# A change to a kernel

A Trainium2 kernel in raw Bass. Each change is traced through the code before it is run; then its result is given, and at the end why.

## The inputs

From the reference program:

~~~python
D_MODEL = 1024
BATCH = 1
SEQ = 512
DEPTH = 2
GRID_W = 64
CTX_LEN = 256
HEAD_DIM = 64
N_GROUPS = 4
MIX_WIDTH = D_MODEL
GROUP_WIDTH = MIX_WIDTH // N_GROUPS
GROUP_HEADS = GROUP_WIDTH // HEAD_DIM
Q_BLOCK = 128
ROPE_THETA = 10000.0
NORM_EPS = 1e-6
NEG_INF = -1e30
GQA_KV_HEADS = 2
MLA_Q_RANK = D_MODEL // 4
MLA_KV_RANK = D_MODEL // 8
MLA_NOPE_DIM = 64
MLA_ROPE_DIM = 32
MLA_V_DIM = GROUP_WIDTH // GROUP_HEADS
RWKV_DECAY_LORA = 64
RWKV_ICLR_LORA = 64
RWKV_GATE_LORA = 160
RWKV_GN_EPS = 64e-5
SWA_KV_HEADS = 2
WINDOW = 128
D_FF = 4 * D_MODEL
A_COLS = GROUP_WIDTH + 2 * GQA_KV_HEADS * HEAD_DIM
B_COLS = MLA_Q_RANK + MLA_KV_RANK + MLA_ROPE_DIM
C_COLS = 3 * GROUP_WIDTH + RWKV_DECAY_LORA + RWKV_ICLR_LORA + RWKV_GATE_LORA
D_COLS = GROUP_WIDTH + 2 * SWA_KV_HEADS * HEAD_DIM
IN_COLS = A_COLS + B_COLS + C_COLS + D_COLS
IN_CUTS = (A_COLS, A_COLS + B_COLS, A_COLS + B_COLS + C_COLS)
kernel_name = 'hybrid_parallel_group_flow_block'
~~~

The reference program's inputs, by name, type and shape:

~~~text
x: float32 [1, 512, 1024]
c: float32 [1, 1024]
ctx: float32 [1, 256, 1024]
c_ctx: float32 [1024]
w_mod: float32 [2, 1024, 6144]
b_mod: float32 [2, 6144]
g_pre_mix: float32 [2, 1024]
g_post_mix: float32 [2, 1024]
g_pre_mlp: float32 [2, 1024]
g_post_mlp: float32 [2, 1024]
w_in: float32 [2, 1024, 2496]
gqa_q_norm: float32 [2, 64]
gqa_k_norm: float32 [2, 64]
mla_q_norm: float32 [2, 256]
mla_kv_norm: float32 [2, 128]
mla_w_uq: float32 [2, 256, 384]
mla_w_ukv: float32 [2, 128, 512]
rwkv_mu: float32 [2, 1056]
rwkv_w0: float32 [2, 2, 256]
rwkv_w2: float32 [2, 2, 64, 256]
rwkv_a0: float32 [2, 2, 256]
rwkv_a2: float32 [2, 2, 64, 256]
rwkv_k_k: float32 [2, 2, 256]
rwkv_k_a: float32 [2, 2, 256]
rwkv_r_k: float32 [2, 4, 64]
rwkv_g2: float32 [2, 160, 256]
rwkv_ln_w: float32 [2, 256]
rwkv_ln_b: float32 [2, 256]
swa_sink: float32 [2, 4]
w_out: float32 [2, 1024, 1024]
w_mlp1: float32 [2, 1024, 4096]
w_mlp2: float32 [2, 4096, 1024]
~~~

## The kernel

This version passes the check below. Parts that the changes do not touch are left out, as marked.

~~~python
from contextlib import ExitStack
import concourse.bass as bass
from concourse import mybir
import numpy as np
ALU = mybir.AluOpType
ACT = mybir.ActivationFunctionType
AX = mybir.AxisListType
F32 = mybir.dt.float32
BF16 = mybir.dt.bfloat16
F32R = mybir.dt.float32r
ds = bass.ds
P = 128
DM = 1024
KT = DM // P
LAT = 512
CTX = 256
TOK = LAT + CTX
NBL, NBC = LAT // P, CTX // P
NB = NBL + NBC
DEPTH = 2
NZ = 20
NMOD = 48
SLOTS = 4
SLAB = 1024
FFG = 4
F_IN = NMOD // SLOTS
F_OUT = F_IN + NZ // SLOTS
F_MLP = F_OUT + KT // SLOTS
FILLS = F_MLP + 2 * FFG * KT // SLOTS
T_OUT = NZ // SLOTS
T_MLP = T_OUT + KT // SLOTS
TILES = T_MLP + 2 * FFG * KT // SLOTS
EPS = 1e-6
GN_EPS = 64e-5
DECAY = 0.6065306597126334
CH = 64
LEVELS = (2, 4, 8, 16, 32)
NEG = -1e30
A_Q, A_K, A_V, D_Q, D_K, D_V, C_Q, C_KV = 0, 2, 3, 4, 6, 7, 8, 10
R_R, R_K, R_V, R_WA, R_GL, R_MISC = 11, 13, 15, 17, 18, 19
PC = {}
# ... lines 42 to 47 left out
NPC = _at
K_ID, K_ONES, K_BD, K_ROT64, K_ROT96 = range(5)
NKF = 5
MASKS_DIR = 2 + 2 + len(LEVELS)
NKM = 2 * MASKS_DIR
W_QB, W_KB, W_VB, W_VA, W_VD = 0, 3072, 6144, 7680, 8448
W_ROPE, W_WMASK, W_UQ, W_UKV = 9472, 11520, 13056, 13824
W_P, W_PT, W_QT = 14336, 15872, 17408
W_U, W_KD, W_G, W_LN = 0, 0, 3072, 17920
W_SCR, SCR = 4608, 6144
W_W2A2, W_G2A, W_G2B, W_SMASK, W_SG, W_A, W_RN = 6400, 7424, 7680, 7936, 8704, 11776, 14848
W_ST = W_SCR + 2 * SCR
WORK = 18432
W_HI, W_LO, W_SPLIT = 0, KT * TOK, 14336
def backbone(nc, xT_d, cT_d, pcol_d, constf_d, constm_d, rope_d, wmask_d, wmod_d, win_d, wout_d, w1_d, w2_d,
             uq_d, ukv_d, w2a2_d, g2_d, ln_d, smask_d, out_d):
    with ExitStack() as ctx:
        place = {}
        def sb(name, cols, dt=F32):
            place[name] = nc.sbuf_base
            return ctx.enter_context(nc.sbuf_tensor(name, [P, cols], dt))
        def sem(name):
            return ctx.enter_context(nc.semaphore(name))
        xT = sb("xT", KT * TOK)
# ... lines 72 to 76 left out
        kf = sb("kf", NKF * P)
# ... lines 78 to 86 left out
        ps = ctx.enter_context(nc.psum_tensor("ps", [P, 4096], F32))
        xv = xT[:, :].rearrange("p (k t) -> p k t", k=KT)
# ... lines 89 to 92 left out
        ident, ones, bd = (kf[:, k * P:(k + 1) * P] for k in (K_ID, K_ONES, K_BD))
# ... lines 94 to 96 left out
        def wv(at, *dims):
            n = int(np.prod(dims))
            if len(dims) == 1:
                return work[:, at:at + n]
            if len(dims) == 2:
                return work[:, at:at + n].rearrange("p (a b) -> p a b", a=dims[0])
            return work[:, at:at + n].rearrange("p (a b c) -> p a b c", a=dims[0], b=dims[1])
# ... lines 104 to 114 left out
        def parts(name, over, at, cols):
            return nc.alloc_sbuf_tensor_at(name, [P, cols], F32R, offset=place[over] + 4 * at)
# ... lines 117 to 128 left out
        sq = zv[:, KT:2 * KT, :]
        NS, RS = 3400, 2560
        rs = ps[:, RS:RS + TOK]
        rcol = small[:, 80:80 + NB]
        AS, ASPREAD = 2900, (1024, 2048, 0, 3072, 1024)
        KS, BONUS = 3844, 3900
# ... lines 135 to 143 left out
        G = []
# ... lines 145 to 161 left out
        def mask(g, k, n=1):
            o = (g * MASKS_DIR + k) * P
            return km[:, o:o + n * P]
        s_const = sem("s_const")
        s_x = sem("s_x")
# ... lines 167 to 176 left out
        s_sq = sem("s_sq")
# ... lines 178 to 185 left out
        s_xup = sem("s_xup")
# ... lines 187 to 189 left out
        s_dve = sem("s_dve")
# ... lines 191 to 228 left out
        s_ksp = sem("s_ksp")
        s_kkn = sem("s_kkn")
        s_prep = sem("s_prep")
        s_bonin = sem("s_bonin")
        s_bonps = sem("s_bonps")
        s_bon = sem("s_bon")
        def pair(name):
            return [sem(f"{name}{g}") for g in range(2)]
# ... lines 237 to 250 left out
        def streams(l):
            return ((NBL, 0), (NBC, NBL)) if l < DEPTH - 1 else ((NBL, 0),)
        SQ = 3 * KT
        SCAN = ((NBC, NBL), (NBL, 0))
        def segs(l, mixed):
            if l == DEPTH - 1 and mixed:
                return ((0, 0, LAT),)
            return ((0, 0, LAT), (1, LAT, TOK))
        class Chain:
            def __init__(self, eng, s):
                self.eng, self.s, self.n, self.i, self.per, self.mark = eng, s, 0, None, 0, 0
            def link(self, ins):
                ins.then_inc(self.s, 1)
                self.n += 1
                if self.i is None:
                    self.eng.wait_ge(self.s, self.n)
                else:
                    self.eng.wait_ge(self.s, self.i * self.per + self.n)
            def enter(self, i, per):
                self.i, self.per, self.mark = i, per, self.n
            def leave(self, trips):
                assert self.n - self.mark == self.per, (self.n - self.mark, self.per)
                self.n = self.mark + trips * self.per
                self.i = None
        ROPES = [("kr", R_MISC)] + [(64, tile) for tile in (A_Q, A_Q + 1, A_K, D_Q, D_Q + 1, D_K)] + [("q", h) for h in range(4)]
        HEADS = [(h, h // 2, slice(64 * (h % 2), 64 * (h % 2) + 64)) for h in range(4)]
        def own_half(o, half):
            return ps[:, o:o + 512].rearrange("p (f c) -> p f c", f=2)[:, :, half * 192:half * 192 + 64]
        block = ctx.enter_context(nc.Block())
        @block.sync
        def _(sp):
            sp.dma_start(cT[:, :], cT_d).then_inc(s_const, 16)
            sp.dma_start(pcol[:, :].rearrange("p (l n) -> p l n", l=DEPTH),
                         pcol_d.rearrange("l p n -> p l n")).then_inc(s_const, 16)
            sp.dma_start(kf[:, :], constf_d).then_inc(s_const, 16)
            used = [0]
            def stream(src, first, n):
                with sp.Fori(0, n // SLOTS) as i:
                    for q in range(SLOTS):
                        sp.wait_ge(s_used[q], 1 + used[0] + i)
                        sp.dma_start(slab[:, q * SLAB:(q + 1) * SLAB],
                                     src[ds(first + i * SLOTS + q, 1), :, :].rearrange("a p n -> (a p) n")
                                     ).then_inc(s_slab[q], 16)
                used[0] += n // SLOTS
            for l in range(DEPTH):
                stream(wmod_d, l * NMOD, NMOD // 2)
                if l == 0:
                    for k in range(KT):
                        sp.dma_start(xv[:, k, :], xT_d[:, k, :]).then_inc(s_x, 16)
                stream(wmod_d, l * NMOD + NMOD // 2, NMOD // 2)
                if l == 0:
                    sp.dma_start(zT[:, 0:NKM * P], constm_d).then_inc(s_maskraw, 16)
                stream(win_d, l * NZ, NZ)
                stream(wout_d, l * KT, KT)
                with sp.Fori(0, FFG) as i:
                    for half, src in ((0, w1_d), (1, w2_d)):
                        for k in range(KT):
                            q = k % SLOTS
                            sp.wait_ge(s_used[q], 1 + i * 4 + (used[0] + 2 * half + k // SLOTS))
                            sp.dma_start(slab[:, q * SLAB:(q + 1) * SLAB],
                                         src[ds(i * KT + (l * FFG * KT + k), 1), :, :].rearrange("a p n -> (a p) n")
                                         ).then_inc(s_slab[q], 16)
                used[0] += 4 * FFG
            sp.wait_ge(s_xup, DEPTH * 2 * KT)
            sp.dma_start(out_d, xv[:, :, 0:LAT]).then_inc(s_out, 16)
            sp.wait_ge(s_out, 16)
        @block.gpsimd
        def _(pool):
# ... lines 319 to 322 left out
            def split(q, fill, tile, hi_done=None):
                src = slab[:, q * SLAB:(q + 1) * SLAB]
                if hi_done is None:
                    pool.wait_ge(s_slab[q], (fill + 1) * 16)
                    pool.wait_ge(s_tile[(q - 2) % SLOTS], tile + (2 if q >= 2 else 1))
                    pool.sem_inc(s_sawslab, 1)
                    ch.link(pool.tensor_copy(whi[q % 2], src))
                else:
                    pool.wait_ge(s_whi, hi_done)
                pool.tensor_tensor(wlo[q % 2], src, whi[q % 2], ALU.subtract).then_inc(s_used[q], 1)
            def splits(n, per, fill, tile, hi=None):
                with pool.Fori(0, n) as i:
                    ch.enter(i, per * SLOTS if hi is None else per * SLOTS // 2)
                    for j in range(per):
                        for q in range(SLOTS):
                            k = j * SLOTS + q - KT
                            done = None if hi is None or k < 0 else i * KT + (hi + k + 1)
                            split(q, i * per + (fill + j), i * per + (tile + j), done)
                    ch.leave(n)
            for l in range(DEPTH):
                pool.wait_ge(s_modT, l + 1)
                for dst, src in ((rope, rope_d), (wmask, wmask_d), (uq, uq_d[l]), (ukv, ukv_d[l])):
# ... lines 345 to 383 left out
                for n, b0 in SCAN:
                    with pool.Fori(0, n) as i:
# ... lines 386 to 396 left out
                        for g in range(2):
# ... lines 398 to 400 left out
                            ch.link(pool.tensor_tensor(
                                r["tt"], r["abr"][:, :, 0:P],
                                mask(g, 3).unsqueeze(1).to_broadcast([P, 4, P]), ALU.mult))
                            pool.tensor_tensor(r["tt"], r["tt"], ident.unsqueeze(1).to_broadcast([P, 4, P]),
                                               ALU.add).then_inc(s_tti[g], 1)
                        ch.leave(n)
# ... lines 407 to 409 left out
                splits(FFG, 4, FILLS * l + F_MLP, TILES * l + T_MLP, FFG * KT * l)
                t = TOK if l < DEPTH - 1 else LAT
                for k in range(1, KT):
                    pool.wait_ge(s_sq, SQ * l + 2 * KT + k + 1)
                    ins = pool.tensor_tensor(sq[:, 0, 0:t], sq[:, 0, 0:t], sq[:, k, 0:t], ALU.add)
                    if k < KT - 1:
                        ch.link(ins)
                ins.then_inc(s_acc, 1)
        @block.scalar
        def _(act):
            nc_ = nc.scalar
            def par(l, name, k=0):
                return pcol[:, l * NPC + PC[name] + k:l * NPC + PC[name] + k + 1]
            act.wait_ge(s_const, 48)
            nc_.activation(silu[:, :], cT[:, :], ACT.Sigmoid).then_inc(s_silu, 1)
            def squares(l, which, src):
                t = TOK if which == 0 or l < DEPTH - 1 else LAT
                for k in range(KT):
                    if which == 0 and l == 0:
                        act.wait_ge(s_x, 16 * KT)
                    elif which == 0:
                        act.wait_ge(s_xup, 16 * l - 8 + k + 1)
                    elif which == 2:
                        act.wait_ge(s_xup, 16 * l + k + 1)
                    else:
                        act.wait_ge(s_ev2, 1 + 32 * l + 24 + k + 1)
                    nc_.activation(sq[:, k, 0:t], src[:, k, 0:t], ACT.Square).then_inc(s_sq, 1)
            def root(n, nb):
                act.wait_ge(s_ssq, n + 1)
                nc_.activation(rcol[:, 0:nb], ps[:, NS:NS + nb], ACT.Sqrt, scale=1.0 / DM,
                               bias=eps[:, 0:1]).then_inc(s_rt, 1)
            def first_parts(l, which):
                for k in range(KT):
                    act.wait_ge(s_xn, 16 * l + 4 * which + k + 1)
                    if which == 0:
                        ins = nc_.activation(pre_hi[0][:, k, :], hv[:, k, :], ACT.Copy)
                    else:
                        for s, a, b in segs(l, True):
                            ins = nc_.activation(pre_hi[2][:, k, a:b], hv[:, k, a:b], ACT.Identity,
                                                 bias=mv[:, 24 + k, s:s + 1])
                    ins.then_inc(s_h, 1)
            for l in range(DEPTH):
                def modulation(first):
                    with act.Fori(0, 6) as i:
                        act.wait_ge(s_used[3], 1 + i + (FILLS * l + first + 1))
                        nc_.activation(work[0:2, ds(i * 512 + first * 512, 512)], ps[0:2, 3584:4096],
                                       ACT.Copy).then_inc(s_modrow, 1)
                modulation(0)
                squares(l, 0, xv)
                root(4 * l, NB)
                modulation(6)
                first_parts(l, 0)
                act.wait_ge(s_masks, 1)
                with act.Fori(0, NZ // SLOTS) as i:
                    for q in range(SLOTS):
                        act.wait_ge(s_tile[q], 1 + i + (TILES * l + 1))
                        nc_.activation(zT[:, ds(i * (SLOTS * TOK) + q * TOK, TOK)],
                                       ps[:, (q % 2) * 1024:(q % 2) * 1024 + TOK], ACT.Copy).then_inc(s_ev, 1)
                act.wait_ge(s_ev, 1 + 60 * l + NZ)
                for n, tile in enumerate((A_Q, A_Q + 1, A_K, C_Q, C_Q + 1, C_KV)):
                    nc_.activation(work[:, n * TOK:(n + 1) * TOK], zv[:, tile, :], ACT.Square).then_inc(s_psq, 1)
# ... lines 471 to 474 left out
                for n in range(12):
                    act.wait_ge(s_pair, 12 * l + n + 1)
                    o = (n % 2) * 3072
                    if n == 0:
                        ins = nc_.activation(wv(W_VA, TOK), ps[:, o:o + TOK], ACT.Copy)
                    elif n == 1:
                        nc_.activation(wv(W_VD + P, LAT), ps[:, o:o + LAT], ACT.Copy)
                        ins = nc_.activation(wv(W_VD + 6 * P, CTX), ps[:, o + LAT:o + TOK], ACT.Copy)
                    elif n < 6:
                        ins = nc_.activation(qB[0:96, n - 2, :], ps[0:96, o:o + TOK], ACT.Copy)
                    elif n < 10:
                        ins = nc_.activation(kB[0:64, n - 6, :], ps[0:64, o:o + TOK], ACT.Copy)
                    elif n == 10:
                        ins = nc_.activation(wv(W_VB, 1024), ps[:, o:o + 1024], ACT.Copy)
                    else:
# ... lines 490 to 495 left out
                for n, b0 in streams(l):
                    nk = NB if b0 == 0 else NBC
                    with act.Fori(0, n) as i:
# ... lines 499 to 507 left out
                        def exps(h):
                            act.wait_ge(s_nm, it * 12 + (h + 1))
                            masked = h >= 8 and b0 == 0
                            w = 640 if masked else nk * P
                            if h >= 2:
                                act.wait_ge(s_T, it * 12 + (h - 1))
                            src = prob[:, h % 2, 0:w] if masked else ps[:, (h % 2) * 1024:(h % 2) * 1024 + w]
                            nc_.activation(prob[:, h % 2, 0:w], src, ACT.Exp, bias=small[:, h:h + 1],
                                           accum_out=small[:, 16 + h:17 + h]).then_inc(s_P, 1)
                            if h >= 8:
                                nc_.activation(small[:, 32 + h:33 + h], par(l, "sink", h - 8), ACT.Exp,
                                               bias=small[:, h:h + 1]).then_inc(s_es, 1)
                        def turned(h):
                            act.wait_ge(s_T, it * 12 + (h + 1))
                            if h >= 2:
                                act.wait_ge(s_O, it * 12 + (h - 1))
                            w = LAT if nk == NB else P
                            nc_.activation(probT[:, h % 2, 0:w], ps[:, 2048:2048 + w], ACT.Copy).then_inc(s_pta, 1)
# ... lines 526 to 565 left out
                for n, b0 in SCAN:
# ... lines 567 to 620 left out
                    step0 = step0 + n
                nbk = NB if l < DEPTH - 1 else NBL
                act.wait_ge(s_rout, 2 * l + 1)
                nc_.activation(small[:, 48:48 + 4 * nbk], small[:, 48:48 + 4 * nbk], ACT.Sqrt).then_inc(s_rt, 1)
                for f in range(KT):
                    act.wait_ge(s_ot, KT * l + f + 1)
                    t = nbk * P
                    nc_.activation(o_hi[:, f, 0:t], ps[:, (f % 2) * 1024:(f % 2) * 1024 + t], ACT.Copy).then_inc(s_ote, 1)
                t = TOK if l < DEPTH - 1 else LAT
                with act.Fori(0, KT // SLOTS) as i:
                    for q in range(SLOTS):
# ... lines 632 to 635 left out
                root(4 * l + 1, nbk)
                squares(l, 2, xv)
                root(4 * l + 2, nbk)
                first_parts(l, 2)
                with act.Fori(0, FFG) as i:
                    def second_weights(k):
                        q = k % SLOTS
                        act.wait_ge(s_slab[q], i * 64 + 16 * (FILLS * l + F_MLP + 2 + k // SLOTS + 1))
                        act.wait_ge(s_tile[(q - 2) % SLOTS], 1 + i * 4 + (TILES * l + T_MLP + 2 + (k - 2) // SLOTS + 1))
                        nc_.activation(whi[q % 2], slab[:, q * SLAB:(q + 1) * SLAB], ACT.Copy).then_inc(s_whi, 1)
# ... lines 646 to 652 left out
                    for k in range(2, KT):
                        second_weights(k)
                squares(l, 3, yT)
                root(4 * l + 3, nbk)
        @block.vector
        def _(dve):
            ch = Chain(dve, s_dve)
            V = nc.vector
            def pars(l, name, n, k=0):
                return pcol[:, l * NPC + PC[name] + k:l * NPC + PC[name] + k + n]
# ... lines 663 to 665 left out
            def gn_roots(n):
                return n // 4 + (1 if n % 4 else 0)
            def add_square(l, which, k, t):
                if which == 1:
                    dve.wait_ge(s_ev, 1 + 60 * l + NZ + k + 1)
                else:
                    dve.wait_ge(s_sq, SQ * l + (which // 2) * KT + k + 1)
                ins = V.tensor_tensor(sq[:, 0, 0:t], sq[:, 0, 0:t], sq[:, k, 0:t], ALU.add)
                if k < KT - 1:
                    ch.link(ins)
                else:
                    ins.then_inc(s_acc, 1)
            def inverse_root(n, t):
                dve.wait_ge(s_rt, n + 1 + gn_roots(n))
                V.reciprocal(rcol[:, 0:t // P], rcol[:, 0:t // P]).then_inc(s_rec, 1)
                dve.wait_ge(s_rs, n + 1)
            def before_mixer(l):
                for k in range(KT + 1):
                    if k < KT:
                        for s, a, b in segs(l, False):
                            ins = V.tensor_scalar(hv[:, k, a:b], hv[:, k, a:b], gv[:, 0, k, s:s + 1], mv[:, k, s:s + 1],
                                                  ALU.mult, ALU.add)
                        ins.then_inc(s_xn, 1)
                    if k:
                        dve.wait_ge(s_h, 16 * l + k)
                        V.tensor_tensor(pre_lo[:, k - 1, :], hv[:, k - 1, :], pre_hi[0][:, k - 1, :],
                                        ALU.subtract).then_inc(s_hlo, 1)
            def before_mlp(l):
                inverse_root(4 * l + 2, TOK if l < DEPTH - 1 else LAT)
                for k in range(KT + 1):
                    if k < KT:
                        for s, a, b in segs(l, True):
                            ins = V.scalar_tensor_tensor(out=hv[:, k, a:b], in0=xv[:, k, a:b], scalar=gv[:, 2, k, s:s + 1],
                                                         in1=rs[:, a:b], op0=ALU.mult, op1=ALU.mult)
                        ins.then_inc(s_xn, 1)
# ... lines 701 to 707 left out
            def post(l, which):
                t = TOK if l < DEPTH - 1 else LAT
                inverse_root(4 * l + which, t)
                for k in range(KT + 2):
                    if k < KT:
                        ch.link(V.tensor_tensor(yT[:, k, 0:t], yT[:, k, 0:t], rs[:, 0:t], ALU.mult))
                        for s, a, b in segs(l, True):
                            ins = V.scalar_tensor_tensor(out=xv[:, k, a:b], in0=yT[:, k, a:b],
                                                         scalar=gv[:, which, k, s:s + 1],
                                                         in1=xv[:, k, a:b], op0=ALU.mult, op1=ALU.add)
                        ins.then_inc(s_xup, 1)
                    if k >= 3:
                        if which == 1:
                            add_square(l, 2, k - 2, t)
                        elif l < DEPTH - 1:
                            add_square(l + 1, 0, k - 2, t)
            for l in range(DEPTH):
                if l == 0:
                    for k in range(1, KT):
                        add_square(l, 0, k, TOK)
                inverse_root(4 * l, TOK)
                for k in range(KT):
                    ins = V.tensor_tensor(hv[:, k, :], xv[:, k, :], rs, ALU.mult)
                ch.link(ins)
                if l == 0:
                    dve.wait_ge(s_maskraw, 16)
                    V.tensor_copy(km[:, :], zT[:, 0:NKM * P]).then_inc(s_masks, 1)
                dve.wait_ge(s_modps, l + 1)
                if l:
                    dve.wait_ge(s_h, 16)
                ch.link(V.tensor_tensor(mv, ps[:, 3584:3584 + 2 * NMOD].rearrange("p (k s) -> p k s", s=2),
                                        pars(l, "b_mod", NMOD).unsqueeze(2).to_broadcast([P, NMOD, 2]), ALU.add))
                for n, (name, part, plus) in enumerate((("g_pre_mix", 8, 1), ("g_post_mix", 16, 0),
                                                        ("g_pre_mlp", 32, 1), ("g_post_mlp", 40, 0))):
# ... lines 742 to 762 left out
                for n, (where, tile) in enumerate(ROPES):
                    p = 96 if where != 64 else P
                    tab = 2 if where != 64 else 0
                    x = qB[0:p, tile, 0:LAT] if where == "q" else zv[0:p, tile, 0:LAT]
                    dst = zv[:, D_V, P:P + LAT] if tile == D_K and where == 64 else x
                    o = 1024 + (n % 4) * 512
                    tmp = work[0:p, W_PT + (n % 2) * LAT:W_PT + (n % 2) * LAT + LAT]
                    dve.wait_ge(s_rot, 11 * l + n + 1)
                    V.tensor_tensor(tmp, ps[0:p, o:o + LAT], rope[0:p, tab + 1, :], ALU.mult)
                    ch.link(V.tensor_tensor(x, x, rope[0:p, tab, :], ALU.mult))
                    if tile == D_K and where == 64:
                        dve.wait_ge(s_pair, 12 * l + 2)
                    V.tensor_tensor(dst, x, tmp, ALU.add).then_inc(s_roped, 1)
# ... lines 776 to 780 left out
                for n, b0 in streams(l):
                    nk = NB if b0 == 0 else NBC
                    win = b0 == 0
                    with dve.Fori(0, n) as i:
                        it = i + (l * NB + b0)
                        ch.enter(i, (8 if win else 4) + 12 + 4)
                        def peak(h):
                            dve.wait_ge(s_S, 1 + it * 12 + (h + 1))
                            o = (h % 2) * 1024
                            src = ps[:, o:o + nk * P]
                            if h >= 8 and win:
                                dve.wait_ge(s_T, it * 12 + (h - 1))
                                V.tensor_tensor(prob[:, h % 2, 0:384], ps[:, o:o + 384],
# ... lines 794 to 803 left out
                        def turned(h):
                            dve.wait_ge(s_T, it * 12 + (h + 1))
                            if h >= 2:
                                dve.wait_ge(s_O, it * 12 + (h - 1))
                            a = LAT if win else P
                            n_ = P if h >= 8 or not win else CTX
                            V.tensor_copy(probT[:, h % 2, a:a + n_], ps[:, 2560:2560 + n_]).then_inc(s_ptd, 1)
                        def normed(h):
# ... lines 812 to 839 left out
                for n in range(4):
                    dve.wait_ge(s_ksp, 4 * l + n + 1)
                    o = 2048 + (n % 2) * 1024
                    V.scalar_tensor_tensor(out=nkk[:, n, :], in0=nkk[:, n, :], scalar=-1.0, in1=ps[:, o:o + TOK],
                                           op0=ALU.mult, op1=ALU.mult).then_inc(s_kkn, 1)
                dve.wait_ge(s_kkn, 4 * (l + 1))
                for n in range(4):
                    dve.wait_ge(s_rpe, 12 * l + n + 3)
# ... lines 848 to 875 left out
                for n, b0 in SCAN:
# ... lines 877 to 943 left out
                    step0 = step0 + n
                nbk = NB if l < DEPTH - 1 else NBL
                for g in range(2):
                    dve.wait_ge(s_ye[g], 1 + NB * (l + 1))
# ... lines 948 to 975 left out
                V.tensor_tensor(mix[:, 0:nbk, 512:768], y, gtok[:, 0:nbk, :], ALU.mult).then_inc(s_rout, 1)
                t = TOK if l < DEPTH - 1 else LAT
                for f in range(KT):
                    dve.wait_ge(s_ote, KT * l + f + 1)
                    V.tensor_tensor(o_lo[:, f, 0:t], ps[:, (f % 2) * 1024:(f % 2) * 1024 + t], o_hi[:, f, 0:t],
                                    ALU.subtract).then_inc(s_otl, 1)
                for k in range(1, KT):
                    add_square(l, 1, k, t)
                post(l, 1)
                before_mlp(l)
# ... lines 986 to 1005 left out
        def _(pe):
            def mm(out, lhsT, rhs, start=True, stop=True):
                return pe.matmul(out, lhsT, rhs, start=start, stop=stop)
            fills = [0]
            def product(hi, lo, o, q, fill, t, ready=None):
                pe.wait_ge(s_used[q], fill + 2)
                for a, b in ((0, LAT), (LAT, TOK)) if t == TOK else ((0, LAT),):
                    out = ps[:, o + a:o + b]
                    for k in range(KT):
                        if ready is not None and a == 0:
                            pe.wait_ge(ready[0], ready[1] + k)
                        w1, w2 = (w[q % 2][:, k * P:(k + 1) * P] for w in (whi, wlo))
                        mm(out, w1, hi[:, k, a:b], k == 0, False)
                        mm(out, w1, lo[:, k, a:b], False, False)
                        ins = mm(out, w2, hi[:, k, a:b], False, k == KT - 1)
                return ins
            def ssq(l, which):
                n = 4 * l + which
                nb = NB if which == 0 or l < DEPTH - 1 else NBL
                pe.wait_ge(s_acc, n + 1)
                for b in range(nb):
                    ins = mm(ps[:, NS + b:NS + b + 1], sq[:, 0, b * P:(b + 1) * P], ones[:, 0:1])
                ins.then_inc(s_ssq, 1)
                pe.wait_ge(s_rec, n + 1)
                for b in range(nb):
                    ins = mm(ps[:, RS + b * P:RS + (b + 1) * P], rcol[:, b:b + 1].to_broadcast([P, P]), ident)
                ins.then_inc(s_rs, 1)
            def spread_heads(o, col):
                for j in range(2):
                    ins = mm(ps[64 * j:64 * j + 64, o:o + P], small[:, col + j:col + j + 1].to_broadcast([P, 64]), ident)
                return ins
            pe.wait_ge(s_silu, 2)
            pe.wait_ge(s_const, 48)
            for l in range(DEPTH):
                t = TOK if l < DEPTH - 1 else LAT
                nbk = t // P
                def modulation(first):
                    with pe.Fori(0, 6) as i:
                        pe.wait_ge(s_modrow, 1 + i + (12 * l + first))
                        for q in range(SLOTS):
                            pe.wait_ge(s_slab[q], i * 16 + 16 * (fills[0] + 1))
                            for j in range(2):
                                k = 2 * q + j
                                ins = mm(ps[0:2, 3584:4096], silu[:, 2 * k:2 * k + 2],
                                         slab[:, q * SLAB + j * 512:q * SLAB + (j + 1) * 512], k == 0, k == KT - 1)
                            ins.then_inc(s_used[q], 1)
                    fills[0] += 6
                modulation(0)
                ssq(l, 0)
                modulation(6)
                pe.wait_ge(s_modrow, 1 + 12 * (l + 1))
                for m in range(NMOD):
                    ins = pe.transpose(ps[:, 3584 + 2 * m:3586 + 2 * m], work[0:2, m * P:(m + 1) * P], ident[0:2, 0:2])
                ins.then_inc(s_modps, 1)
                with pe.Fori(0, NZ // SLOTS) as i:
                    for q in range(SLOTS):
                        tile = i * SLOTS + (60 * l + q)
                        if l or q >= 2:
                            pe.wait_ge(s_ev, 1 + tile - 1)
                        else:
                            pe.wait_ge(s_ev, 1 + i * SLOTS)
                        ins = product(pre_hi[0], pre_lo, (q % 2) * 1024, q, i + fills[0], TOK,
                                      (s_hlo, 16 * l + 1) if q == 0 else None)
                        ins.then_inc(s_tile[q], 1)
                fills[0] += NZ // SLOTS
                pe.wait_ge(s_ev, 1 + 60 * l + NZ)
                def turn(n, tile):
                    o = (n % 2) * 3072
                    for b in range(NB):
                        ins = pe.transpose(ps[:, o + b * P:o + (b + 1) * P], zv[:, tile, b * P:(b + 1) * P], ident)
                    ins.then_inc(s_pair, 1)
                def latent(n):
# ... lines 1078 to 1092 left out
                def rotate(n):
                    where, tile = ROPES[n]
                    o = 1024 + (n % 4) * 512
                    if n >= 4:
                        pe.wait_ge(s_roped, 11 * l + n - 3)
                    if where == 64:
                        ins = mm(ps[:, o:o + LAT], rot64, zv[:, tile, 0:LAT])
                    else:
                        x = qB[0:96, tile, 0:LAT] if where == "q" else zv[0:96, tile, 0:LAT]
                        ins = mm(ps[0:96, o:o + LAT], rot96, x)
                    ins.then_inc(s_rot, 1)
# ... lines 1104 to 1117 left out
                for n, o in enumerate(ASPREAD):
# ... lines 1119 to 1124 left out
                    for b in range(NB):
                        if n < 3:
                            ins = spread_heads(o + b * P, 12 * n + 2 * b)
                        else:
                            r = small[:, 18 + 6 * n + b:19 + 6 * n + b].to_broadcast([P, P])
                            ins = mm(ps[:, o + b * P:o + (b + 1) * P], r, ident)
                    ins.then_inc(s_psp, 1)
                pe.wait_ge(s_pn, 6 * (l + 1))
                for n in range(7):
                    rotate(n)
                pe.wait_ge(s_atab, 64 * (l + 1))
                pe.wait_ge(s_pn, 6 * (l + 1))
                for n in range(2, 12):
                    latent(n)
                for n in range(7, 11):
                    rotate(n)
                pe.wait_ge(s_paire, 12 * (l + 1))
                pe.wait_ge(s_roped, 11 * (l + 1))
                pe.wait_ge(s_krc, l + 1)
                pe.wait_ge(s_pads, 2 * (l + 1))
                pe.wait_ge(s_qz, l + 1)
                for n, b0 in streams(l):
                    win = b0 == 0
                    nk = NB if win else NBC
                    with pe.Fori(0, n) as i:
                        it = i + (l * NB + b0)
                        def scores(h):
                            if h >= 2:
                                pe.wait_ge(s_P, 1 + it * 12 + (h - 1))
                            else:
# ... lines 1155 to 1159 left out
                            else:
                                rows = slice(0, P)
                                q = (qa, None, qd)[grp][:, hh, :]
                                k = zv[:, (A_K, None, D_K)[grp], :]
                            if win and grp == 2:
                                if hh == 0:
                                    pe.wait_ge(s_kw, i + (NBL * l + 1))
                                mm(ps[:, o:o + 384], q, kwin[rows, :])
                            elif win:
                                mm(ps[:, o:o + LAT], q, k[rows, 0:LAT])
                            oc = o + LAT if win else o
                            mm(ps[:, oc:oc + CTX], q, k[rows, LAT:TOK]).then_inc(s_S, 1)
                        def turns(h):
                            pe.wait_ge(s_P, 1 + it * 12 + (h + 1))
                            pe.wait_ge(s_pta, 1 + it * 12 + h)
                            pe.wait_ge(s_ptd, 1 + it * 12 + h)
                            for b in range(5 if win and h >= 8 else nk):
                                c = 2048 + b * (P if win else 512)
                                ins = pe.transpose(ps[:, c:c + P],
                                                   prob[:, h % 2, b * P:(b + 1) * P], ident)
                            ins.then_inc(s_T, 1)
                        def output(h):
# ... lines 1182 to 1187 left out
                            kb = list(range(NB)) if win else list(range(NBL, NB))
                            if grp == 2 and win:
                                kb = [0, 1, 2, NBL, NBL + 1]
                            for j, b in enumerate(kb):
                                if grp == 0:
                                    v = vA[:, b, :]
                                elif grp == 1:
                                    v = vB[:, b, (hh // 2) * P:(hh // 2) * P + P]
                                elif win and j < 3:
                                    v = work[:, ds(i * P + (W_VD + j * P), P)]
                                else:
# ... lines 1199 to 1212 left out
                for n in range(12):
# ... lines 1214 to 1216 left out
                    if n < 2:
                        for b in range(NB):
                            ins = pe.transpose(ps[:, o + b * P:o + (b + 1) * P], zv[:, R_V + n, b * P:(b + 1) * P], ident)
                    elif n < 10:
                        if n == 2:
                            pe.wait_ge(s_gate, 2 * l + 1)
                            pe.wait_ge(s_rtab, 64 * (l + 1))
                        c = (512 if n < 6 else 0) + ((n - 2) % 4) * P
                        for a, b in ((0, LAT), (LAT, TOK)):
                            ins = mm(ps[:, o + a:o + b], w2a2[:, c:c + P], zv[:, R_WA, a:b])
                    else:
                        for b in (range(4) if n == 10 else range(4, 6)):
                            c = o + (b % 4) * 256
                            mm(ps[:, c:c + 256], zv[:, R_GL, b * P:(b + 1) * P], g2a, True, False)
                            ins = mm(ps[:, c:c + 256], zv[0:32, R_MISC, b * P:(b + 1) * P], g2b, False, True)
                    ins.then_inc(s_rp, 1)
                    if n == 1:
                        pe.wait_ge(s_kkq, 4 * (l + 1))
                        for m in range(4):
                            for b in range(NB):
                                c = KS + 12 * m + 2 * b
                                ins = mm(ps[:, c:c + 2], rn[:, m, b * P:(b + 1) * P], bd[:, 0:P:64])
                        ins.then_inc(s_kks, 1)
                    if n == 3:
                        pe.wait_ge(s_krec, l + 1)
                        for m in range(4):
                            if m >= 2:
                                pe.wait_ge(s_kkn, 4 * l + m - 1)
                            for b in range(NB):
                                ins = spread_heads(2048 + (m % 2) * 1024 + b * P, 12 * m + 2 * b)
                            ins.then_inc(s_ksp, 1)
                pe.wait_ge(s_gate, 2 * l + 2)
                pe.wait_ge(s_kkn, 4 * (l + 1))
                for b in range(NB):
                    for f in range(2):
                        ins = mm(ps[:, BONUS + b * 4 + 2 * f:BONUS + 2 + b * 4 + 2 * f], bonus_in[:, f, b * P:(b + 1) * P],
                                 bd[:, 0:P:64])
                ins.then_inc(s_bonps, 1)
                pe.wait_ge(s_bon, l + 1)
                pe.wait_ge(s_prep, 5 * l + 5)
                step0 = NB * l
                for n, b0 in SCAN:
                    with pe.Fori(0, n) as i:
                        it = i + step0
                        for g in range(2):
                            r, o = G[g], g * 2048
                            pe.wait_ge(s_AR[g], 1 + it + 1)
                            pe.wait_ge(s_BK[g], 1 + it + 1)
                            pe.wait_ge(s_ye[g], 1 + it)
                            pe.wait_ge(s_Sn[g], 1 + it * 2)
                            for f in range(2):
                                ins = mm(ps[:, o + 512 * f:o + 512 * f + 512], r["bt"][:, f, :],
                                         r["ar"][:, 2 * f:2 * f + 2, :, :].rearrange("p h j t -> p (h j t)"))
                            ins.then_inc(s_pre[g], 1)
                            for f in range(2):
                                ins = mm(ps[:, o + 1024 + 512 * f:o + 1536 + 512 * f], r["kt"][:, f, :],
                                         r["ar"][:, 2 * f:2 * f + 2, :, :].rearrange("p h j t -> p (h j t)"))
                            ins.then_inc(s_pre[g], 1)
                        for g in range(2):
                            r, o = G[g], g * 2048
                            pe.wait_ge(s_msk[g], it * 3 + 1)
                            for j, src in enumerate([r["ar"][:, h, 0, :] for h in range(4)] +
                                                    [r[x][:, f, :] for x in ("bt", "kt") for f in range(2)]):
                                ins = pe.transpose(ps[:, o + j * P:o + (j + 1) * P], src, ident)
                            ins.then_inc(s_pre[g], 1)
                            pe.wait_ge(s_msk[g], it * 3 + 2)
# ... lines 1283 to 1286 left out
                        for j in range(last + 1):
                            for g in range(2):
# ... lines 1289 to 1298 left out
                                if j:
                                    for h, f, rows in HEADS:
                                        ins = pe.transpose(ps[:, o + 512 + P * h:o + 512 + P * (h + 1)],
                                                           r["t"][:, h, :], ident)
                                    ins.then_inc(s_Tt[g], 1)
                            for g in range(2):
# ... lines 1305 to 1360 left out
                                ins.then_inc(s_dS[g], 1)
                        for g in range(2):
                            r, o = G[g], g * 2048
                            for h, f, rows in HEADS:
                                out = ps[:, o + 1024 + P * h:o + 1024 + P * (h + 1)]
                                two = [P, 2, 64]
                                mm(out, r["ar"][:, h, 1, :], st[g][:, f, :, :].rearrange("p s i -> p (s i)"), True, False)
                                mm(out, r["abr"][:, h, P:256], r["u"][:, h, :].unsqueeze(1).to_broadcast(two), False, False)
                                ins = mm(out, r["akr"][:, h, P:256],
                                         r["vs"][:, 64 * h:64 * h + 64].unsqueeze(1).to_broadcast(two), False, True)
                            ins.then_inc(s_y[g], 1)
                    step0 = step0 + n
                pe.wait_ge(s_rout, 2 * (l + 1))
                for g in range(2):
                    pe.wait_ge(s_Sn[g], 1 + 2 * NB * (l + 1))
                for f in range(KT):
                    if f >= 2:
                        pe.wait_ge(s_otl, KT * l + f - 1)
                    for b in range(nbk):
                        ins = pe.transpose(ps[:, (f % 2) * 1024 + b * P:(f % 2) * 1024 + (b + 1) * P],
                                           mix[:, b, f * P:(f + 1) * P], ident)
                    ins.then_inc(s_ot, 1)
                pe.wait_ge(s_otl, KT * (l + 1))
                with pe.Fori(0, KT // SLOTS) as i:
                    for q in range(SLOTS):
                        pe.wait_ge(s_ev, 1 + i * SLOTS + (60 * l + NZ + q - 1))
                        product(o_hi, o_lo, (q % 2) * 1024, q, i + fills[0], t).then_inc(s_tile[q], 1)
                fills[0] += KT // SLOTS
                ssq(l, 1)
                ssq(l, 2)
                with pe.Fori(0, FFG) as i:
                    for k in range(KT):
                        q = k % SLOTS
                        pe.wait_ge(s_ev, 1 + i * KT + (60 * l + NZ + KT + k - 1))
                        product(pre_hi[2], pre_lo, (k % 2) * 1024, q, i * 4 + (fills[0] + k // SLOTS), t,
                                (s_hlo, 16 * l + 9) if k == 0 else None).then_inc(s_tile[q], 1)
                    for k in range(KT):
                        q = k % SLOTS
                        if k >= 2:
                            pe.wait_ge(s_ev2, 1 + i * KT + (32 * l + k - 1))
                        else:
                            pe.wait_ge(s_ev2, 1 + i * KT + 32 * l)
# ... lines 1403 to 1406 left out
def constants():
    kf = np.zeros((NKF, P, P), np.float32)
    kf[K_ID] = np.eye(P)
    kf[K_ONES] = 1.0
    kf[K_BD, 0:64, 0:64] = kf[K_BD, 64:, 64:] = 1.0
    inv = {d: (np.float32(10000.0) ** (-np.arange(d // 4, dtype=np.float32) / np.float32(d // 4))).astype(np.float32)
           for d in (64, 32)}
    t = np.arange(LAT)
    place = ((t // 64).astype(np.float32), (t % 64).astype(np.float32))
    def rotation(dim, base, size, matrix, cos, sin):
        n = dim // 4
        for part in range(2):
            ang = place[part][None, :] * inv[dim][:, None]
            for half in range(2):
                at = base + part * 2 * n + half * n
                other = base + part * 2 * n + (1 - half) * n
                cos[at:at + n] = np.cos(ang)
                sin[at:at + n] = np.sin(ang)
                for j in range(n):
                    matrix[other + j, at + j] = -1.0 if half == 0 else 1.0
    rope = np.zeros((4, P, LAT), np.float32)
    rope[2] = 1.0
    for base in (0, 64):
        rotation(64, base, P, kf[K_ROT64], rope[0], rope[1])
    rotation(32, 64, 96, kf[K_ROT96], rope[2], rope[3])
    row, col = np.arange(P)[:, None], np.arange(P)[None, :]
    same = (row // CH) == (col // CH)
    km = []
    for g in range(2):
        before = (lambda a, b: a < b) if g == 0 else (lambda a, b: a > b)
# ... lines 1437 to 1449 left out
    smask[:, ::CH] = 0.0
    return (kf.transpose(1, 0, 2).reshape(P, -1), km.transpose(1, 0, 2).reshape(P, -1),
            rope.transpose(1, 0, 2), wmask.transpose(1, 0, 2), smask)
def kernel(**inputs):
# ... lines 1454 to 1456 left out
    L = DEPTH
    def tiles(v):
        return v.reshape(L, -1, P).transpose(0, 2, 1)
    def slabs(w):
        n = w.shape[2] // P
        return w.reshape(L, KT, P, n, P).transpose(0, 3, 2, 1, 4).reshape(L * n, P, KT * P)
# ... lines 1463 to 1469 left out
    mu = np.concatenate([a["rwkv_mu"], np.zeros((L, 96), np.float32)], axis=1)
    mod = a["w_mod"].reshape(L, SLOTS, 2, P, 12, 512).transpose(0, 4, 1, 3, 2, 5).reshape(L * NMOD, P, 1024)
    pcol = np.concatenate([
        tiles(a["b_mod"]), tiles(a["g_pre_mix"]), tiles(a["g_post_mix"]), tiles(a["g_pre_mlp"]), tiles(a["g_post_mlp"]),
        tiles(np.tile(a["gqa_q_norm"], (1, 2))), tiles(np.tile(a["gqa_k_norm"], (1, 2))), tiles(a["mla_q_norm"]),
        tiles(a["mla_kv_norm"]), tiles(mu), tiles(a["rwkv_w0"].reshape(L, -1)), tiles(a["rwkv_a0"].reshape(L, -1)),
        tiles(a["rwkv_k_k"].reshape(L, -1)), tiles(a["rwkv_k_a"].reshape(L, -1)), tiles(a["rwkv_r_k"].reshape(L, -1)),
        np.broadcast_to(a["swa_sink"][:, None, :], (L, P, 4))], axis=2)
    kf, km, rope, wmask, smask = constants()
    g2 = np.zeros((L, P, 512), np.float32)
    g2[:, :, 0:256] = a["rwkv_g2"][:, 0:P]
# ... lines 1481 to 1498 left out
    args = [nc.dram_tensor(f"{k}_dram", v.shape, mybir.dt.from_np(v.dtype), kind="ExternalInput").ap() for k, v in data.items()]
    args.append(nc.dram_tensor("out_dram", (P, KT, LAT), F32, kind="ExternalOutput").ap())
# ... lines 1501 to 1505 left out
~~~

## The check

Each version is built for the chip and then run in the instruction-level simulator with its race detector on. The run must end, and the outputs must be finite and agree with the reference within bounds. A version can fail by a data race, a semaphore race, a deadlock, NaN or inf, wrong values, a read of memory that it has not written, or a refusal by the build. The simulator fills memory that was never written with NaN and refuses most reads of bytes that still belong to an earlier tile.

## Change 1, to the kernel above

~~~diff
--- before.py
+++ after.py
@@ -293,11 +293,11 @@
                                      ).then_inc(s_slab[q], 16)
                 used[0] += n // SLOTS
             for l in range(DEPTH):
-                stream(wmod_d, l * NMOD, NMOD // 2)
+                stream(wmod_d, l * NMOD, NMOD // 4)
                 if l == 0:
                     for k in range(KT):
                         sp.dma_start(xv[:, k, :], xT_d[:, k, :]).then_inc(s_x, 16)
-                stream(wmod_d, l * NMOD + NMOD // 2, NMOD // 2)
+                stream(wmod_d, l * NMOD + NMOD // 4, 3 * NMOD // 4)
                 if l == 0:
                     sp.dma_start(zT[:, 0:NKM * P], constm_d).then_inc(s_maskraw, 16)
                 stream(win_d, l * NZ, NZ)
@@ -423,13 +423,9 @@
             act.wait_ge(s_const, 48)
             nc_.activation(silu[:, :], cT[:, :], ACT.Sigmoid).then_inc(s_silu, 1)
             def squares(l, which, src):
-                t = TOK if which == 0 or l < DEPTH - 1 else LAT
+                t = TOK if l < DEPTH - 1 else LAT
                 for k in range(KT):
-                    if which == 0 and l == 0:
-                        act.wait_ge(s_x, 16 * KT)
-                    elif which == 0:
-                        act.wait_ge(s_xup, 16 * l - 8 + k + 1)
-                    elif which == 2:
+                    if which == 2:
                         act.wait_ge(s_xup, 16 * l + k + 1)
                     else:
                         act.wait_ge(s_ev2, 1 + 32 * l + 24 + k + 1)
@@ -455,7 +451,6 @@
                         nc_.activation(work[0:2, ds(i * 512 + first * 512, 512)], ps[0:2, 3584:4096],
                                        ACT.Copy).then_inc(s_modrow, 1)
                 modulation(0)
-                squares(l, 0, xv)
                 root(4 * l, NB)
                 modulation(6)
                 first_parts(l, 0)
@@ -675,6 +670,11 @@
                     ch.link(ins)
                 else:
                     ins.then_inc(s_acc, 1)
+            def squares(l):
+                for k in range(KT):
+                    V.tensor_tensor(sq[:, k, :], xv[:, k, :], xv[:, k, :], ALU.mult).then_inc(s_sq, 1)
+                for k in range(1, KT):
+                    add_square(l, 0, k, TOK)
             def inverse_root(n, t):
                 dve.wait_ge(s_rt, n + 1 + gn_roots(n))
                 V.reciprocal(rcol[:, 0:t // P], rcol[:, 0:t // P]).then_inc(s_rec, 1)
@@ -719,12 +719,10 @@
                     if k >= 3:
                         if which == 1:
                             add_square(l, 2, k - 2, t)
-                        elif l < DEPTH - 1:
-                            add_square(l + 1, 0, k - 2, t)
             for l in range(DEPTH):
                 if l == 0:
-                    for k in range(1, KT):
-                        add_square(l, 0, k, TOK)
+                    dve.wait_ge(s_x, 16 * KT)
+                squares(l)
                 inverse_root(4 * l, TOK)
                 for k in range(KT):
                     ins = V.tensor_tensor(hv[:, k, :], xv[:, k, :], rs, ALU.mult)
@@ -1030,6 +1028,9 @@
                 for b in range(nb):
                     ins = mm(ps[:, RS + b * P:RS + (b + 1) * P], rcol[:, b:b + 1].to_broadcast([P, P]), ident)
                 ins.then_inc(s_rs, 1)
+            def keep_clock(o, n):
+                for _ in range(n):
+                    mm(ps[:, o:o + 512], ident, kf[:, 0:512])
             def spread_heads(o, col):
                 for j in range(2):
                     ins = mm(ps[64 * j:64 * j + 64, o:o + P], small[:, col + j:col + j + 1].to_broadcast([P, 64]), ident)
@@ -1057,6 +1058,7 @@
                 for m in range(NMOD):
                     ins = pe.transpose(ps[:, 3584 + 2 * m:3586 + 2 * m], work[0:2, m * P:(m + 1) * P], ident[0:2, 0:2])
                 ins.then_inc(s_modps, 1)
+                keep_clock(0, 11)
                 with pe.Fori(0, NZ // SLOTS) as i:
                     for q in range(SLOTS):
                         tile = i * SLOTS + (60 * l + q)
@@ -1139,6 +1141,7 @@
                 for n in range(7, 11):
                     rotate(n)
                 pe.wait_ge(s_paire, 12 * (l + 1))
+                keep_clock(0, 7)
                 pe.wait_ge(s_roped, 11 * (l + 1))
                 pe.wait_ge(s_krc, l + 1)
                 pe.wait_ge(s_pads, 2 * (l + 1))
@@ -1231,6 +1234,7 @@
                             ins = mm(ps[:, c:c + 256], zv[0:32, R_MISC, b * P:(b + 1) * P], g2b, False, True)
                     ins.then_inc(s_rp, 1)
                     if n == 1:
+                        keep_clock(2048, 3)
                         pe.wait_ge(s_kkq, 4 * (l + 1))
                         for m in range(4):
                             for b in range(NB):
@@ -1245,19 +1249,22 @@
                             for b in range(NB):
                                 ins = spread_heads(2048 + (m % 2) * 1024 + b * P, 12 * m + 2 * b)
                             ins.then_inc(s_ksp, 1)
+                pe.wait_ge(s_kkn, 4 * (l + 1))
+                keep_clock(2048, 6)
                 pe.wait_ge(s_gate, 2 * l + 2)
-                pe.wait_ge(s_kkn, 4 * (l + 1))
                 for b in range(NB):
                     for f in range(2):
                         ins = mm(ps[:, BONUS + b * 4 + 2 * f:BONUS + 2 + b * 4 + 2 * f], bonus_in[:, f, b * P:(b + 1) * P],
                                  bd[:, 0:P:64])
                 ins.then_inc(s_bonps, 1)
+                keep_clock(2048, 2)
                 pe.wait_ge(s_bon, l + 1)
                 pe.wait_ge(s_prep, 5 * l + 5)
                 step0 = NB * l
                 for n, b0 in SCAN:
                     with pe.Fori(0, n) as i:
                         it = i + step0
+                        keep_clock(0, 3)
                         for g in range(2):
                             r, o = G[g], g * 2048
                             pe.wait_ge(s_AR[g], 1 + it + 1)
@@ -1370,6 +1377,7 @@
                                          r["vs"][:, 64 * h:64 * h + 64].unsqueeze(1).to_broadcast(two), False, True)
                             ins.then_inc(s_y[g], 1)
                     step0 = step0 + n
+                keep_clock(0, 20 if l < DEPTH - 1 else 14)
                 pe.wait_ge(s_rout, 2 * (l + 1))
                 for g in range(2):
                     pe.wait_ge(s_Sn[g], 1 + 2 * NB * (l + 1))
@@ -1387,6 +1395,7 @@
                         product(o_hi, o_lo, (q % 2) * 1024, q, i + fills[0], t).then_inc(s_tile[q], 1)
                 fills[0] += KT // SLOTS
                 ssq(l, 1)
+                keep_clock(0, 22 if l < DEPTH - 1 else 15)
                 ssq(l, 2)
                 with pe.Fori(0, FFG) as i:
                     for k in range(KT):
~~~

### Trace

1. Hunks in order.
- sync: the modulation stream is cut 12/36 slabs instead of 24/24; touches `s_x`, `s_slab`, `s_used`.
- scalar: `squares` loses its `which == 0` branches and their waits on `s_x` and `s_xup`; the call `squares(l, 0, xv)` goes.
- vector: new `squares(l)` writes `sq`, reads `xv`, increments `s_sq`, then runs `add_square(l, 0, k, TOK)` for k = 1..7. `post` loses its `add_square(l + 1, 0, ...)`. Layer 0 waits on `s_x` at 128.
- tensor: `keep_clock(o, n)` writes `ps[:, o:o + 512]`, one bank, n times, with no wait or increment. It is placed at o = 0 (bank 0) and o = 2048 (bank 4). The wait on `s_kkn` moves ahead of `s_gate`.

2. Stream cut. `NMOD // 4` = 12, so 3 trips; `3 * NMOD // 4` = 36, so 9 trips. `used[0]` still grows by 12, and the second source starts at `l * NMOD + 12`. Fill numbers for `s_used` and `s_slab` are unchanged, and the mask DMA still follows fill 12. Each `xv` tile adds 16 to `s_x`, and the vector wait of `16 * KT` = 128 is the full count.

3. Can the new order of layer 0 deadlock? Vector waits for x, which sync sends after 3 fills. PE runs `modulation(0)` over 6 fills, fed by 3 + 3 of the stream, and then `ssq(0, 0)` waits for `s_acc` >= 1 from vector's last add. Scalar's `root(0, NB)` follows `s_ssq`. Vector before that needs PE only for the slabs that `modulation(0)` frees for sync, and those trips come ahead of `ssq(0, 0)`, so no cycle forms.

4. `s_sq` now has increments from two engines. Layer 0: vector adds 1..8, and `add_square` k = 1 waits for 2, k = 7 for 8. Scalar's `squares(0, 2, xv)` adds 9..16 after `s_xup`, which comes after vector passed 8. `squares(0, 3, yT)` adds 17..24, and pool waits up to 24 before `s_acc`. Vector's layer 1 increments follow `inverse_root(3, ...)`, reached through `s_acc`, `s_ssq`, `s_rt`. So counts 25..32 cannot mix with scalar's. Each wait has one meaning.

5. `sq` reuse in layer 1: the earlier readers are pool's adds and PE's `ssq(0, 3)`; `s_rt` in `inverse_root` comes after both. The adds inside `squares` read sq tiles k and 0 after `s_sq` has counted both, and successive sums are linked. This closes.

6. Reads of `xv` by `squares`. In layer 0 the wait `dve.wait_ge(s_x, 16 * KT)` covers them. In layer 1, who wrote `xv`? Vector itself, in `post(0, 3)`. At k = 7 that loop issues a linked `yT` multiply, whose wait proves that k = 0..6 are finished. It then issues two `scalar_tensor_tensor` writes, `xv[:, 7, 0:512]` and `xv[:, 7, 512:768]`, the last with `then_inc(s_xup, 1)`. At k = 8 and 9 both remaining branches do nothing, since `which` is 3.

7. Then layer 1 begins: `if l == 0` skips the only wait, and `squares(1)` issues eight multiplies with no wait. The eighth reads `xv[:, 7, :]`. Is there a wait on `s_xup` or `s_dve` between? None is printed. Formerly scalar waited on `16 * l - 8 + k + 1`, that is 16 for k = 7, and vector then waited on `s_sq`. Those removed waits carried the order.

8. Does the vector queue order it anyway? The Trainium skill's VectorE page says the drain between instructions is not a visibility fence, and that a same-engine read after write needs a semaphore. It also says that one intervening vector operation removed the stale data in the measurement; here seven stand between, so stale bytes are unlikely on the chip. A detector that follows semaphores would still find no order. The kernel itself waits for such pairs everywhere printed: `ch.link(...yT...)` in `post`, the self-wait `dve.wait_ge(s_kkn, 4 * (l + 1))`, and scalar's self-wait on `s_ev` before its squares. Lines 986 to 1005, which hold the end of the layer, are left out; the diff does not touch them.

9. `keep_clock` operands: `ident` and `kf[:, 0:512]` are fp32 in SBUF, `kf` has 640 columns, and `s_const` is waited for before the layer loop. The output is one bank. Legal.

10. `keep_clock(0, 11)`: in layer 1 the earlier readers of bank 0 are the first MLP product's evictions; scalar's squares wait `s_ev2`, and the chain to `s_acc`, awaited by `ssq(1, 0)`, covers them. In layer 0 there is no earlier reader. `keep_clock(0, 7)` follows `s_paire` at `12 * (l + 1)`; `rotate` uses columns 1024 to 3071 and does not meet bank 0. The spread at o = 0 is covered by `s_pn`.

11. `keep_clock(2048, 3)` at n == 1: bank 4 was last read by scalar's `turned`. PE's `output` consumes `probT`, but its waits are left out. The later 6 and 2 follow `s_kkn` at `4 * (l + 1)`, after the spread readers. `BONUS` = 3900 lies in bank 7. No conflict in print.

12. `keep_clock(0, 22)`: `ssq(l, 1)` waits for `s_acc`, built on all eight `s_ev` evictions, so bank 0 is free.

13. `keep_clock(0, 3)` opens each scan trip before `s_AR`, `s_BK`, `s_ye[0]` and `s_Sn[0]`. Those waits used to precede the first write of columns 0 to 511. At trip 1, y of trip 0 lies at 1024 to 1535, bank 2. Bank 0 would conflict only if the state product or another late result sits there; lines 1305 to 1360 are left out. The same question stands for `keep_clock(0, 20 ...)` before `s_rout` and `s_Sn`. This is open, and any fault would again be unordered access to a bank.

14. Weighing. Counts, progress and operands hold. The printed fault is the layer 1 read of `xv[:, 7, :]` against vector's own two preceding writes, with no semaphore between; it lies in the code on every schedule. The scan's bank 0 writes ahead of their waits would come earlier but rest on unseen lines. Both are of the same kind. A data race is the forecast, with doubt over how strictly same-engine order is judged.

Verdict before the run: it fails with a data race (chance of passing: 30 in 100).

### Result

The version failed with a data race.

~~~text
RaceCondition: Single-core race (core 0)
READ(xT) without proper synchronization with prior op WRITE(xT) which is DVE instruction #1108, but this READ is only synchronized with DVE instructions through #1107.
Prior Instruction I-5323 : DVE TensorScalarPtr wait:S[s_dve]>=320 out=[dt.float32@xT_set+5376:[[6144, 128], [1, 512]]] in=[dt.float32@zT_set+5376:[[15360, 128], [1, 512]], dt.float32@gain_set+62:[[64, 128], [1, 1]], dt.float32@xT_set+5376:[[6144, 128], [1, 512]]] op0=AluOpType.mult reverse0=False op1=AluOpType.add reverse1=False apply_transpose=False is_tensor_scalar_addr=False is_scalar_tensor_tensor=True is_tensor_tensor_scan=False negate_second_output=False 
Current Instruction I-5332 : DVE TensorTensor out=[dt.float32@zT_set+11520:[[15360, 128], [1, 768]]] in=[dt.float32@xT_set+5376:[[6144, 128], [1, 768]], dt.float32@xT_set+5376:[[6144, 128], [1, 768]]] op=AluOpType.mult  update:S[s_sq]++1
~~~

## Trying a fix

Steps 6 and 7 found this: DVE #1108 (I-5323) writes `xv[:, 7, 0:512]`, since 5376 = 7 * 768, and I-5332 is the eighth multiply of `squares(1)`. Its `s_dve` >= 320 belongs to the writer. The reader needs a wait on tile 7's last `s_xup`: 16.

~~~diff
--- before.py
+++ after.py
@@ -723,4 +723,6 @@
                 if l == 0:
                     dve.wait_ge(s_x, 16 * KT)
+                else:
+                    dve.wait_ge(s_xup, 16 * l)
                 squares(l)
                 inverse_root(4 * l, TOK)
~~~

Each layer raises `s_xup` 8 times in `post(l, 1)` and 8 in `post(l, 3)`, so 16 before layer 1 marks the second write of tile 7, which follows #1108 on the same queue. Vector itself issued every counted increment, so no deadlock arises and later increments follow the wait. What remains is layer 1's `keep_clock` writes, above all those in the scan, whose bank readers are partly left out; layer 0 likely ran the same pattern cleanly. Chance of passing: 86 in 100.

The patched version passed the check.

The pass confirms that the missing `s_xup` wait was the fault for the check. The patch cures it for the check, and no chip run was made. Ahead of `squares(l)` it holds back all eight multiplies, although only the eighth lacked order; by the code, a wait just before that one would order the read and leave the other seven free (not run). The forecast's "layer 0 likely ran the same pattern cleanly" rested partly on left-out lines. No `keep_clock` hunk was tested alone.

## Why change 1 failed

The deciding rule is the message's: an earlier write on the same engine must be synchronized before a read. The VectorE page of the Trainium skill says that the drain does not make a same-engine read after write safe and that AWS's compiler asks for a semaphore there, but it also measured that one intervening vector operation removes the stale data. Before the change, scalar computed these squares behind its wait on `16 * l - 8 + k + 1` of `s_xup`, which covered both writes.

On a chip. Only the checker objects to this; by the code and the pages no harm to the result on a chip follows (not run).

The trace in hindsight. Steps 6 and 7 decided it. One clause of step 7 is false: vector's wait on `s_sq` was not removed but moved, with `add_square`, behind the eight multiplies. In layer 1 only scalar's wait on `s_xup` is gone, and it had ordered the read of `xv`. The verdict does not rest on that clause. Step 8's seven intervening instructions count from the second write; the first, which the message names, has eight.

The message settles the doubt about strictness: the checker does judge same-engine order. It also shows that left-out lines 986 to 1005 supply no saving wait. The doubt in step 13, which rested on unseen lines 1305 to 1360, concerned `keep_clock(0, 3)` and the later `keep_clock(0, 20 ...)`. The patched version keeps both unchanged and passed, so in the simulator they raised nothing. Step 11's doubt about the left-out waits of `output` ended the same way.

To carry over. When a computation moves from another engine onto the engine that wrote its input, list the removed cross-engine waits and check that a semaphore wait still covers the last writes, here the k = 7 `xv` pieces issued after the final `ch.link`.
